# A change to a kernel

A Trainium2 kernel in raw Bass. Each change is traced through the code before it is run; then its result is given, and at the end why.

## The inputs

From the reference program:

~~~python
D_MODEL = 1024
BATCH = 1
SEQ = 512
DEPTH = 1
DEC_BATCH = 1
DEC_SEQ = 512
PAST_LEN = 128
MIX_WIDTH = D_MODEL
MLA_WIDTH = MIX_WIDTH // 2
POOL_WIDTH = MIX_WIDTH - MLA_WIDTH
N_HEADS = 8
QK_NOPE_DIM = 64
QK_ROPE_DIM = 32
QK_HEAD_DIM = QK_NOPE_DIM + QK_ROPE_DIM
V_HEAD_DIM = MLA_WIDTH // N_HEADS
Q_LORA_RANK = D_MODEL // 4
KV_LORA_RANK = D_MODEL // 8
ROPE_THETA = 10000.0
Q_BLOCK = 128
POOL_WINDOWS = (2, 4, 8, 16)
N_POOL_GROUPS = len(POOL_WINDOWS)
POOL_GROUP_DIM = POOL_WIDTH // N_POOL_GROUPS
IN_WIDTH = Q_LORA_RANK + KV_LORA_RANK + QK_ROPE_DIM + POOL_WIDTH
D_FF = 2816
CONV_WIDTH = 3
PLE_DIM = 256
EPS = 1e-6
kernel_name = 'hybrid_mla_pool_encoder'
_drawn_inputs = setup_inputs
def setup_inputs(seed: int = 0) -> dict:
    key = jax.random.key(seed)
    ks = jax.random.split(key, 24)
    f32 = jnp.float32
    def nrm(k, shape, fan_in):
        return jax.random.normal(k, shape, f32) * (fan_in ** -0.5)
    def gain(k, shape):
        return 1.0 + 0.05 * jax.random.normal(k, shape, f32)
    L = DEPTH
    return {
        'x_prompt': jax.random.normal(ks[0], (BATCH, SEQ, D_MODEL), f32),
        'x_sample': jax.random.normal(ks[1], (DEC_BATCH, DEC_SEQ, D_MODEL), f32),
        'p_prompt': jax.random.normal(ks[2], (DEPTH, BATCH, SEQ, PLE_DIM), f32),
        'p_sample': jax.random.normal(ks[3], (DEPTH, DEC_BATCH, DEC_SEQ, PLE_DIM), f32),
        'norm1': gain(ks[4], (L, D_MODEL)),
        'w_in': nrm(ks[5], (L, D_MODEL, IN_WIDTH), D_MODEL),
        'q_a_norm': gain(ks[6], (L, Q_LORA_RANK)),
        'w_q_b': nrm(ks[7], (L, Q_LORA_RANK, N_HEADS, QK_HEAD_DIM), Q_LORA_RANK),
        'kv_a_norm': gain(ks[8], (L, KV_LORA_RANK)),
        'w_kv_b': nrm(ks[9], (L, KV_LORA_RANK, N_HEADS, QK_NOPE_DIM + V_HEAD_DIM), KV_LORA_RANK),
        'pool_w': nrm(ks[10], (L, N_POOL_GROUPS, POOL_GROUP_DIM, POOL_GROUP_DIM), POOL_GROUP_DIM),
        'pool_scale': gain(ks[11], (L, POOL_WIDTH)),
        'w_out': nrm(ks[12], (L, MIX_WIDTH, D_MODEL), MIX_WIDTH),
        'norm2': gain(ks[13], (L, D_MODEL)),
        'w_up': nrm(ks[14], (L, D_MODEL, 2 * D_FF), D_MODEL),
        'conv_w': nrm(ks[15], (L, CONV_WIDTH, 2 * D_FF), CONV_WIDTH),
        'conv_b': 0.02 * jax.random.normal(ks[16], (L, 2 * D_FF), f32),
        'w_down': nrm(ks[17], (L, D_FF, D_MODEL), D_FF),
        'norm3': gain(ks[18], (L, D_MODEL)),
        'w_ple_gate': nrm(ks[19], (L, D_MODEL, D_MODEL), D_MODEL),
        'b_ple_gate': 0.02 * jax.random.normal(ks[20], (L, D_MODEL), f32),
        'w_ple_proj': nrm(ks[21], (L, PLE_DIM, D_MODEL), PLE_DIM),
        'final_norm': gain(ks[22], (D_MODEL,)),
    }
def setup_inputs(seed=0):
    import zlib
    import numpy as np
    out = dict(_drawn_inputs(seed))
    spreads = {}
    factors = {'q_a_norm': 8.0,
     'kv_a_norm': 8.0,
     'conv_b': 18.047,
     'norm3': 200.0,
     'b_ple_gate': 200.0,
     'pool_scale': 8.0,
     'norm2': 6.879,
     'p_prompt': 2.794,
     'p_sample': 2.796,
     'w_ple_gate': 3.976,
     'w_ple_proj': 2.785}
    for name, (base, spread) in spreads.items():
        noise = np.random.default_rng([zlib.crc32(name.encode()), seed]).standard_normal(out[name].shape)
        drawn = base * np.exp(spread * noise) if base else spread * noise
        out[name] = __import__('jax').numpy.asarray(drawn.astype(out[name].dtype))
    for name, factor in factors.items():
        out[name] = (out[name] * factor).astype(out[name].dtype)
    return out
~~~

## The kernel

This version passes the check below. Parts that the changes do not touch are left out, as marked.

~~~python
from contextlib import ExitStack
import numpy as np
import concourse.bass as bass
from concourse import mybir
F32 = mybir.dt.float32
F32R = mybir.dt.float32r
ACT = mybir.ActivationFunctionType
ALU = mybir.AluOpType
AX_X = mybir.AxisListType.X
P = 128
D = 1024
S = 512
NSEQ = 2
KT = D // P
TT = S // P
Q_RANK, KV_RANK, ROPE, NOPE, V_DIM, HEADS = 256, 128, 32, 64, 64, 8
HEAD = NOPE + ROPE
POOL_WINDOWS = (2, 4, 8, 16)
PAD = 8
UB = S + 2 * PAD
FF = 2816
FT = FF // P
NPAIR = FT // 2
EPS = 1e-6
N1 = 4 * 2 * FT
N2, N3, GQ = N1 + KT, N1 + 2 * KT, N1 + 3 * KT
GKV, PSC, BG = GQ + 2, GQ + 3, GQ + 7
# ... lines 28 to 34 stand in the diff
        def sb(name, shape, dt=F32):
            return ctx.enter_context(nc.sbuf_tensor(name, shape, dt))
        def sem(name):
            return ctx.enter_context(nc.semaphore(name))
        XT = sb("XT", [P, NSEQ * KT * S])
        XH = sb("XH", [P, NSEQ, KT, S], F32R)
        XL = sb("XL", [P, NSEQ, KT, S], F32R)
        xt = XT[:, :].rearrange("p (s k t) -> p s k t", s=NSEQ, k=KT)
        R = sb("R", [P, NSEQ, S])
        ident = sb("ident", [P, P])
        ones = sb("ones", [P, P])
        par = sb("par", [P, NPAR])
        WR = sb("WR", [P, 2, KT, P])
        WH = sb("WH", [P, 2, KT, P], F32R)
        WL = sb("WL", [P, 2, KT, P], F32R)
        diag = sb("diag", [P, TT, P])
        edge = sb("edge", [P, 4, 2 * PAD])
        V_COL, R_COL, SSX, NB, RS, RC, FS, FV, FR, HALF, CP = 0, 40, 80, 88, 92, 96, 100, 116, 124, 132, 140
        col = sb("col", [P, CP + 32])
        SF = sb("SF", [P, 5124])
        with ExitStack() as tail:
            TL = tail.enter_context(nc.sbuf_tensor("TL", [P, 4 * D], F32))
        GHL = sb("GHL", [P, 2, 2, NSEQ, S], F32R)
        WDHL = sb("WDHL", [P, 2, 2, D], F32R)
        CHL = sb("CHL", [P, 2, 3, NSEQ, S], F32R)
# ... lines 60 to 62 left out
        SQT = SF[:, 1028:1540]
# ... lines 64 to 73 left out
        QTMP = SQT
        QH, QL = GHL[:, 0], GHL[:, 1]
        KH = WDHL[:, 0].rearrange("p h (s t) -> p h s t", s=NSEQ)
# ... lines 77 to 86 stand in the diff
        PLH = WDHL[:, 0].rearrange("p k (a m) -> p a k m", m=P)
        PLL = WDHL[:, 1].rearrange("p k (a m) -> p a k m", m=P)
        PH, PL = CHL[:, 0], CHL[:, 1]
        gain_row = TL[:, 0:D]
# ... lines 91 to 96 stand in the diff
        win_in = [sem(f"win_in{i}") for i in range(2)]
# ... lines 98 to 104 stand in the diff
        w_hi, w_lo, rot_done = sem("w_hi"), sem("w_lo"), sem("rot_done")
        consts_set, par_tr, par_copied = sem("consts_set"), sem("par_tr"), sem("par_copied")
        x_tr, x_hi, x_split, x_sq = sem("x_tr"), sem("x_hi"), sem("x_split"), sem("x_sq")
        v_ready, col_ready, diag_ready, rb_ready = sem("v_ready"), sem("col_ready"), sem("diag_ready"), sem("rb_ready")
        r_copied, sq_ready, ss_ready = sem("r_copied"), sem("sq_ready"), sem("ss_ready")
        acc_ready, acc_free = sem("acc_ready"), sem("acc_free")
        kr_step, kr_ready, kr_hi, kr_done = sem("kr_step"), sem("kr_ready"), sem("kr_hi"), sem("kr_done")
# ... lines 112 to 117 left out
        k_hi, k_lo = sem("k_hi"), sem("k_lo")
        s_ready, max_ready, exp_done, rc_ready, p_norm = (sem(n) for n in (
            "s_ready", "max_ready", "exp_done", "rc_ready", "p_norm"))
        p_tr, pt_ready, o_ready, o_hi, o_lo = (sem(n) for n in ("p_tr", "pt_ready", "o_ready", "o_hi", "o_lo"))
        wo_ready, x2_ready, sq_mul, sq_sum = sem("wo_ready"), sem("x2_ready"), sem("sq_mul"), sem("sq_sum")
        sq_zero = sem("sq_zero")
        x2_hi, x2_lo = sem("x2_hi"), sem("x2_lo")
# ... lines 125 to 132 stand in the diff
            "gate_ready", "ple_ready", "gz_ready", "sig_ready", "gp_ready", "x4_ready"))
        f_tr, f_sq, f_sum, f_v, f_r, f_out = (sem(n) for n in ("f_tr", "f_sq", "f_sum", "f_v", "f_r", "f_out"))
        block = ctx.enter_context(nc.Block())
        def slot(n):
            return n % 2
        def f_bank(g):
            return ps[[2, 3, 6, 7, 2, 3, 6, 7, 2, 3, 6, 7, 0, 1, 4, 5][g]]
        def mm3(pe, out, wh, wl, xh, xl, first, last):
            pe.matmul(out, wh, xh, start=first, stop=False)
            pe.matmul(out, wh, xl, start=False, stop=False)
            return pe.matmul(out, wl, xh, start=False, stop=last)
        def split_w_hi(act, n, free, count, cols=KT, base=0):
# ... lines 145 to 147 left out
        def split_w_lo(dve, n, count, cols=KT, base=0):
            dve.wait_ge(w_hi, count + 1)
            dve.tensor_tensor(WL[:, slot(n), base:cols, :], WR[:, slot(n), base:cols, :],
                              WH[:, slot(n), base:cols, :].bitcast(F32), ALU.subtract).then_inc(w_lo, 1)
# ... lines 152 to 181 left out
        def wtile(v):
            return v.rearrange("(k p) m -> p k m", p=P)
        @block.sync
        def _(sp):
# ... lines 186 to 217 left out
            for s in range(NSEQ):
                if s == 0:
                    for n in range(T_OUT, T_OUT + 4):
                        sp.wait_ge(w_lo, n - 1)
                        sp.dma_start(WR[:, slot(n), :, :], wtile(w["w_out"][:, (n - T_OUT) * P:(n - T_OUT + 1) * P])).then_inc(ring_in[slot(n)], 16)
                    sp.wait_ge(o_lo, 2 * HEADS)
                    for q in range(4):
                        sp.dma_start(XT[:, q * 2048:(q + 1) * 2048], xt_dram[:, q * 2048:(q + 1) * 2048]).then_inc(xt_back[q], 16)
                with sp.Fori(0 if s else 2, KT // 2) as i:
                    for c in range(2):
# ... lines 228 to 281 stand in the diff
        @block.tensor
        def _(pe):
            def x_unit(u):
                s, f = divmod(u, KT)
# ... lines 286 to 302 left out
            def sums(bank, s):
                for t in range(TT):
                    ins = pe.matmul(ps[bank][:, s * TT + t:s * TT + t + 1], SQ[:, s, t * P:(t + 1) * P], ones[:, 0:1],
                                    start=True, stop=True)
                return ins
            def spread(q, bank):
                pe.wait_ge(diag_ready, q + 1)
                pe.matmul(ps[bank][:, :], ones[:, :], diag[:, :, :], start=True, stop=True).then_inc(rb_ready, 1)
# ... lines 311 to 475 left out
            def up(i, c, fresh=False, seqs=range(NSEQ)):
                n = T_UP + c
                pe.wait_ge(w_lo, i * 4 + (n + 1))
                for s in seqs:
                    if c >= 2:
                        pe.wait_ge(u_ready, i * 8 + 2 * (c - 2) + s + 1)
                    elif not fresh:
                        pe.wait_ge(u_ready, i * 8 + (2 * c + s - 3))
                    for k in range(KT):
                        if fresh and c == 0:
                            pe.wait_ge(x2_lo, s * KT + k + 1)
# ... lines 487 to 513 stand in the diff
                ins = sums(6, s)
            ins.then_inc(ss_ready, 1)
            up(0, 0, fresh=True, seqs=[1])
            spread(B_X2, 4)
# ... lines 518 to 564 stand in the diff
                    for h in range(2):
                        g = (s * TT + t) * 2 + h
                        if 4 <= g < 12:
                            pe.wait_ge(f_out, g - 3)
                        for f in range(4):
# ... lines 570 to 603 stand in the diff
        def _(act):
            small = [("norm1", 8), ("norm2", 8), ("norm3", 8), ("q_a_norm", 2), ("kv_a_norm", 1), ("pool_scale", 4),
                     ("b_ple_gate", 8)]
# ... lines 607 to 638 left out
            def copy_r(q, bank):
                act.wait_ge(rb_ready, q + 1)
                act.activation(R[:, q % 2, :], ps[bank][:, :], ACT.Copy).then_inc(r_copied, 1)
# ... lines 642 to 768 left out
            def ring_hi(n, more, free, count):
                act.wait_ge(ring_in[slot(n)], more * 8 + 16 * ((n - T_OUT) // 2 + 1))
                split_w_hi(act, n, free, count)
# ... lines 772 to 787 left out
            def convolve(i, c):
                f, val = divmod(c, 2)
                for s in range(NSEQ):
                    t, r = i * 8 + (2 * c + s), i * 4 + (2 * f + s)
                    act.wait_ge(u_ready, t + 1)
                    if val:
                        act.wait_ge(silu_done, r + 1)
                    elif f or not isinstance(i, int):
                        act.wait_ge(g_ready, r - 1)
                    tap, bias = (col[:, CP + 2 * (2 * q + val) + f:CP + 2 * (2 * q + val) + f + 1] for q in (1, 3))
                    act.activation(C[:, s, :], U[:, s, 1:S + 1], ACT.Identity, scale=tap, bias=bias).then_inc(tap1, 1)
                for s in range(NSEQ):
# ... lines 800 to 858 stand in the diff
                        g = 2 * t + h
                        act.wait_ge(f_tr, g + 1)
                        if g >= 2:
# ... lines 862 to 888 stand in the diff
            def f32(v):
                return v.bitcast(F32)
            dve.memset(ones[:, :], 1.0).then_inc(consts_set, 1)
            dve.memset(col[:, HALF:HALF + 8], -0.5).then_inc(consts_set, 1)
            dve.wait_ge(par_tr, 1)
            dve.tensor_copy(par[:, N1:NPAR], ps[7][:, 0:NPAR - N1]).then_inc(par_copied, 1)
# ... lines 895 to 910 left out
            def mean(out, total, n, done=None):
                dve.tensor_scalar(out, total, 1.0 / n, EPS, ALU.mult, ALU.add).then_inc(done, 1)
# ... lines 913 to 1116 left out
            def taps(i, c):
                f, val = divmod(c, 2)
                tap_l, tap_r = (col[:, CP + 2 * (2 * q + val) + f:CP + 2 * (2 * q + val) + f + 1] for q in (0, 2))
                for s in range(NSEQ):
                    t = i * 8 + (2 * c + s)
                    dve.wait_ge(tap1, t + 1)
                    dve.scalar_tensor_tensor(C[:, s, :], U[:, s, 0:S], tap_l, C[:, s, :], ALU.mult, ALU.add).then_inc(tap0, 1)
                for s in range(NSEQ):
                    t = i * 8 + (2 * c + s)
                    dve.wait_ge(tap0, t + 1)
                    dve.scalar_tensor_tensor(C[:, s, :], U[:, s, 2:S + 2], tap_r, C[:, s, :], ALU.mult, ALU.add).then_inc(conv_done, 1)
            def product(i, f):
                for s in range(NSEQ):
# ... lines 1130 to 1144 stand in the diff
                    for s in range(NSEQ):
                        if first and c == 0:
# ... lines 1147 to 1206 stand in the diff
                    dve.tensor_tensor(col[:, FV + t:FV + t + 1], col[:, FS + 2 * t:FS + 2 * t + 1],
                                      col[:, FS + 2 * t + 1:FS + 2 * t + 2], ALU.add).then_inc(f_sum, 1)
                    dve.wait_ge(f_sum, t + 1)
                    mean(col[:, FV + t:FV + t + 1], col[:, FV + t:FV + t + 1], D, f_v)
                stats(tiles[0])
                for t in tiles:
                    if t + 1 in tiles:
                        stats(t + 1)
                    dve.wait_ge(f_r, t + 1)
                    if t >= 3:
                        dve.wait_ge(out_done[t % 3], 16 * (t // 3))
                    for h in range(2):
                        cols = slice(h * S, (h + 1) * S)
                        dve.scalar_tensor_tensor(OT[:, t % 3, cols], f_bank(2 * t + h)[:, :],
# ... lines 1221 to 1251 stand in the diff
            def rot_columns(n, k):
                q = ROPE // 2
                pool.tensor_scalar(WR[:, slot(n), 0:k, HEAD:HEAD + q], WR[:, slot(n), 0:k, HEAD - q:HEAD], -1.0, 1.0,
                                   ALU.mult, ALU.mult).then_inc(rot_done, 1)
                pool.tensor_copy(WR[:, slot(n), 0:k, HEAD + q:P], WR[:, slot(n), 0:k, NOPE:NOPE + q]).then_inc(rot_done, 1)
            def root(q, n, count):
                pool.wait_ge(v_ready, count)
                pool.tensor_tensor(col[:, R_COL + 4 * q:R_COL + 4 * q + n], col[:, V_COL + 4 * q:V_COL + 4 * q + n],
                                   col[:, HALF:HALF + n], ALU.pow).then_inc(col_ready, 1)
# ... lines 1261 to 1316 left out
            with pool.Fori(1, NPAIR) as i:
                place_taps(i)
            pool.wait_ge(g_ready, 4 * NPAIR)
            pool.memset(SQ[:, :, :], 0.0).then_inc(sq_zero, 1)
            pool.wait_ge(sq_zero, 2)
            for k in range(NSEQ * KT):
                s = k // KT
# ... lines 1324 to 1331 stand in the diff
                                   ALU.pow).then_inc(f_r, 1)
_WEIGHTS = ["norm1", "w_in", "q_a_norm", "w_q_b", "kv_a_norm", "w_kv_b", "pool_w", "pool_scale", "w_out", "norm2",
            "w_up", "conv_w", "conv_b", "w_down", "norm3", "w_ple_gate", "b_ple_gate", "w_ple_proj", "final_norm"]
def _constants():
    inv = 1.0 / (10000.0 ** (np.arange(0, ROPE, 2, dtype=np.float32) / ROPE))
    ang = np.arange(S, dtype=np.float32)[:, None] * inv[None, :]
    emb = np.concatenate([ang, ang], axis=-1).T
    cos, sin = np.cos(emb).astype(np.float32), np.sin(emb).astype(np.float32)
    scale = np.float32(HEAD ** -0.5)
# ... lines 1341 to 1356 left out
    p_in = [dram(n, np.asarray(inputs[n])[0, 0]) for n in ("p_prompt", "p_sample")]
# ... lines 1358 to 1363 left out
~~~

## The check

Each version is built for the chip and then run in the instruction-level simulator with its race detector on. The run must end, and the outputs must be finite and agree with the reference within bounds. A version can fail by a data race, a semaphore race, a deadlock, NaN or inf, wrong values, a read of memory that it has not written, or a refusal by the build. The simulator fills memory that was never written with NaN and refuses most reads of bytes that still belong to an earlier tile. The race detector takes semaphore waits and drains, with what follows from them, as order. Queue order serves between TensorE's matmuls and transposes, except in the row-tile case below; on another engine it does not order a compute instruction's write after an earlier compute instruction's read, whatever the distance. It also counts as data races, when nothing orders them, two engines on one PSUM bank and 32-partition quadrant, reads included; two matmuls from different row tiles of one tiling mode into one bank and quadrant; and two Pool instructions in which different Q7 cores both read or both write the same 16 partitions, the cores being counted from each operand's start partition. A wait on an engine's compute instruction covers its earlier compute instructions. Most reads of SBUF or PSUM bytes last written under another tensor's name are refused, padding included.

## Change 1, to the kernel above

~~~diff
--- before.py
+++ after.py
@@ -28,7 +28,8 @@
 NPAR = BG + KT
 T_IN, T_POOL, T_ATT, T_OUT = 0, 8, 9, 17
 T_UP = T_OUT + NSEQ * KT
-T_GATE = T_UP + 4 * NPAIR
+T_DN = T_UP + 4 * NPAIR
+T_GATE = T_DN + NSEQ * FT
 B_X, B_KV, B_Q, B_X2, B_X3 = 0, 2, 4, 6, 8
 def encoder(nc, x, p_in, w, y, consts):
     with ExitStack() as ctx:
@@ -77,10 +78,11 @@
         KL = WDHL[:, 1].rearrange("p h (s t) -> p h s t", s=NSEQ)
         U = SF[:, 0:1028].rearrange("p (s t) -> p s t", s=NSEQ)
         C = SF[:, 1028:2052].rearrange("p (s t) -> p s t", s=NSEQ)
-        SG = SF[:, 2052:3076].rearrange("p (s t) -> p s t", s=NSEQ)
-        WDR = SF[:, 3076:5124].rearrange("p (k m) -> p k m", k=2)
-        sq3 = [SQT, SF[:, 1540:2052]]
-        ptok = SF[:, 2052:3076].rearrange("p (t d) -> p t d", t=TT)
+        SG = SF[:, 2052:4100].rearrange("p (f s t) -> p f s t", f=2, s=NSEQ)
+        GR = SF[:, 4100:5124].rearrange("p (a t) -> p a t", a=2)
+        GH, GL = GHL[:, 0, :, 0, :], GHL[:, 1, :, 0, :]
+        sq3 = [SF[:, 2052:2564], SF[:, 2564:3076]]
+        ptok = TL[:, 0:2048].rearrange("p (s t d) -> p s t d", s=NSEQ, t=TT)
         PLR = SF[:, 3076:3588].rearrange("p (a k m) -> p a k m", a=2, k=2)
         GZ = SF[:, 3588:4612].rearrange("p (a t) -> p a t", a=2)
         GS = [SF[:, 4612:5124], SF[:, 1540:2052]]
@@ -91,6 +93,7 @@
         OT = TL[:, D:4 * D].rearrange("p (a d) -> p a d", a=3)
         ps = [ctx.enter_context(nc.psum_tensor(f"ps{b}", [P, 512], F32)) for b in range(8)]
         xt_dram = nc.dram_tensor("xt_scratch", (P, NSEQ * KT * S), F32, kind="Internal").ap()
+        g_dram = nc.dram_tensor("g_scratch", (P, FT * NSEQ * S), F32, kind="Internal").ap()
         ident_in, gains_in, taps_in, tabs_in, edge_in, row_in = (sem(n) for n in (
             "ident_in", "gains_in", "taps_in", "tabs_in", "edge_in", "row_in"))
         x_in = [sem(f"x_in{i}") for i in range(2 * TT)]
@@ -98,7 +101,9 @@
         ring_in = [sem(f"ring_in{i}") for i in range(2)]
         poolw_in, wq_in, wkv_in = sem("poolw_in"), sem("wq_in"), sem("wkv_in")
         ple_in = [sem(f"ple_in{i}") for i in range(2)]
-        wd_in, p_in_sem = sem("wd_in"), sem("p_tokens_in")
+        p_in_sem = sem("p_tokens_in")
+        g_out = [sem(f"g_out{i}") for i in range(2)]
+        g_in = [sem(f"g_in{i}") for i in range(2)]
         xt_spilled = [sem(f"xt_spilled{i}") for i in range(2)]
         xt_back = [sem(f"xt_back{i}") for i in range(4)]
         out_done = [sem(f"out_done{i}") for i in range(3)]
@@ -125,8 +130,7 @@
         up_ready, u_ready, tap1, tap0, conv_done, silu_done, g_ready = (sem(n) for n in (
             "up_ready", "u_ready", "tap1", "tap0", "conv_done", "silu_done", "g_ready"))
         cp_ready, u_pads = sem("cp_ready"), sem("u_pads")
-        g_hi, g_lo, wd_hi, wd_lo, dn_ready, dn_free = (sem(n) for n in (
-            "g_hi", "g_lo", "wd_hi", "wd_lo", "dn_ready", "dn_free"))
+        g_hi, g_lo, dn_tile, dn_ready, dn_free = (sem(n) for n in ("g_hi", "g_lo", "dn_tile", "dn_ready", "dn_free"))
         x3_hi, x3_lo, x3_sq, p_tr_ready, p_hi, p_lo = (sem(n) for n in ("x3_hi", "x3_lo", "x3_sq", "p_tr_ready", "p_hi", "p_lo"))
         pl_hi, pl_lo = sem("pl_hi"), sem("pl_lo")
         gate_ready, ple_ready, gz_ready, sig_ready, gp_ready, x4_ready = (sem(n) for n in (
@@ -228,54 +232,76 @@
                         n = T_OUT + s * KT + c
                         sp.wait_ge(w_lo, i * 2 + (n - 1))
                         sp.dma_start(WR[:, slot(n), :, :], wtile(w["w_out"][:, bass.ds(i * P * 2 + c * P, P)])).then_inc(ring_in[slot(n)], 16)
-            def load_pair(i, first=False):
-                for c in range(4):
-                    n = T_UP + c
-                    f = (c // 2) * P + (c % 2) * FF
-                    sp.wait_ge(w_lo, i * 4 + (n - 1))
-                    sp.dma_start(WR[:, slot(n), :, :], wtile(w["w_up"][:, bass.ds(i * 2 * P + f, P)])).then_inc(ring_in[slot(n)], 16)
-                    if c == 1:
-                        if not first:
-                            sp.wait_ge(wd_lo, i)
-                        sp.dma_start(WDR, w["w_down"][bass.ds(i * 2 * P, 2 * P), :].rearrange("(k p) m -> p k m", p=P)).then_inc(wd_in, 16)
-            load_pair(0, first=True)
+            sp.dma_start(ptok[:, 0], p_in[0].rearrange("(t p) d -> p t d", p=P)).then_inc(p_in_sem, 16)
+            sp.dma_start(ptok[:, 1], p_in[1].rearrange("(t p) d -> p t d", p=P)).then_inc(p_in_sem, 16)
+            def load_up(i, c):
+                n = T_UP + c
+                f = (c // 2) * P + (c % 2) * FF
+                sp.wait_ge(w_lo, i * 4 + (n - 1))
+                sp.dma_start(WR[:, slot(n), :, :], wtile(w["w_up"][:, bass.ds(i * 2 * P + f, P)])).then_inc(ring_in[slot(n)], 16)
+            def store_g(i, f):
+                sp.wait_ge(g_ready, i * 4 + (2 * f + 2))
+                sp.dma_start(g_dram[:, bass.ds(i * 4 * S + f * 2 * S, 2 * S)],
+                             SG[:, f].rearrange("p s t -> p (s t)")).then_inc(g_out[f], 16)
+            for c in range(4):
+                load_up(0, c)
             with sp.Fori(1, NPAIR) as i:
-                load_pair(i)
+                load_up(i, 0)
+                store_g(i - 1, 0)
+                load_up(i, 1)
+                load_up(i, 2)
+                store_g(i - 1, 1)
+                load_up(i, 3)
+            def load_down(s, k, c):
+                j = s * FT + c
+                sp.wait_ge(w_lo, k + (T_DN + j - 1))
+                sp.dma_start(WR[:, slot(T_DN + j), :, :],
+                             w["w_down"][bass.ds(k * P + c * P, P), :].rearrange("p (a m) -> p a m", m=P)).then_inc(ring_in[slot(T_DN + j)], 16)
+            def load_g(s, k, c, first=False):
+                j = s * FT + c
+                if not first:
+                    sp.wait_ge(g_lo, k + (j - 1))
+                sp.dma_start(GR[:, slot(j), :], g_dram[:, bass.ds(k * 2 * S + (c * 2 * S + s * S), S)]).then_inc(g_in[slot(j)], 16)
+            load_down(0, 0, 0)
+            store_g(NPAIR - 1, 0)
+            load_down(0, 0, 1)
+            for c in range(2):
+                sp.wait_ge(g_out[c], 16)
+                load_g(0, 0, c, first=True)
+            load_down(0, 0, 2)
+            load_down(0, 0, 3)
+            store_g(NPAIR - 1, 1)
+            load_g(0, 0, 2)
+            load_g(0, 0, 3)
+            for c in range(2):
+                sp.wait_ge(g_out[c], 16 * NPAIR)
+            for s in range(NSEQ):
+                with sp.Fori(0 if s else 2, FT // 2) as q:
+                    for c in range(2):
+                        load_down(s, q * 2, c)
+                        load_g(s, q * 2, c)
             def store(s):
                 for t in range(TT):
                     g = s * TT + t
                     sp.wait_ge(f_out, 2 * (g + 1))
                     sp.dma_start(y[s][t * P:(t + 1) * P, :], OT[:, g % 3, :]).then_inc(out_done[g % 3], 16)
-            for s in range(NSEQ):
-                def gate_load(i, c):
-                    n = T_GATE + s * KT + c
-                    sp.wait_ge(w_lo, i * 2 + (n - 1))
-                    sp.dma_start(WR[:, slot(n), :, :], wtile(w["w_ple_gate"][:, bass.ds(i * P * 2 + c * P, P)])).then_inc(ring_in[slot(n)], 16)
-                def ple_load(i, c):
-                    sp.dma_start(PLR[:, c], wtile(w["w_ple_proj"][:, bass.ds(i * P * 2 + c * P, P)])).then_inc(ple_in[c], 16)
-                if s == 0:
-                    gate_load(0, 0)
-                    gate_load(0, 1)
-                    sp.wait_ge(wd_lo, NPAIR)
-                    ple_load(0, 0)
-                    ple_load(0, 1)
-                    sp.wait_ge(g_lo, 4 * NPAIR)
-                else:
-                    sp.wait_ge(p_tr_ready, 2)
-                sp.dma_start(ptok, p_in[s].rearrange("(t p) d -> p t d", p=P)).then_inc(p_in_sem, 16)
-                def both_loads(i):
-                    for c in range(2):
-                        gate_load(i, c)
-                        sp.wait_ge(pl_lo, i * 2 + (s * KT + c - 1))
-                        ple_load(i, c)
-                with sp.Fori(1 - s, KT // 2 - s) as i:
-                    both_loads(i)
-                if s == 0:
-                    sp.wait_ge(dn_ready, 16 * NPAIR)
+            def gate_load(k):
+                m, n = k % KT, T_GATE + k
+                sp.wait_ge(w_lo, n - 1)
+                sp.dma_start(WR[:, slot(n), :, :], wtile(w["w_ple_gate"][:, m * P:(m + 1) * P])).then_inc(ring_in[slot(n)], 16)
+            def ple_load(k):
+                m = k % KT
+                if k >= 2:
+                    sp.wait_ge(pl_lo, k - 1)
+                sp.dma_start(PLR[:, k % 2], wtile(w["w_ple_proj"][:, m * P:(m + 1) * P])).then_inc(ple_in[k % 2], 16)
+            for k in range(NSEQ * KT):
+                gate_load(k)
+                ple_load(k)
+                if k == KT:
+                    sp.wait_ge(dn_ready, 8 * NSEQ)
                     sp.dma_start(gain_row, w["final_norm"].partition_broadcast(P)).then_inc(row_in, 16)
-                else:
+                if k == NSEQ * KT - 3:
                     store(0)
-                    both_loads(KT // 2 - 1)
             store(1)
             for a in range(3):
                 sp.wait_ge(out_done[a], 16 * ((NSEQ * TT + 2 - a) // 3))
@@ -487,27 +513,25 @@
                         ins = mm3(pe, ps[2 * (c % 2) + s][:, :], WH[:, slot(n), k, :], WL[:, slot(n), k, :],
                                   XH[:, s, k, :], XL[:, s, k, :], k == 0, k == KT - 1)
                     ins.then_inc(up_ready, 1)
-            def down(i, s, last=False):
-                def half(m, k):
-                    ms = slice(m * P, (m + 1) * P)
-                    return mm3(pe, ps[4 + (s * KT + m) % 4][:, :], WDHL[:, 0, k, ms], WDHL[:, 1, k, ms],
-                               GHL[:, 0, k, s, :], GHL[:, 1, k, s, :], k == 0, k == 1)
-                begun = 0
-                if s == 0:
-                    pe.wait_ge(wd_lo, i + 1)
+            def turn_p(s):
+                pe.wait_ge(p_in_sem, 16 * (s + 1))
+                for k in range(2):
+                    for t in range(TT):
+                        ins = pe.transpose(ps[4 + 2 * s + k][:, t * P:(t + 1) * P], ptok[:, s, t, k * P:(k + 1) * P], ident[:, :])
+                    ins.then_inc(p_tr_ready, 1)
+            def down(s, q, c, first=False, last=False):
+                j = s * FT + c
+                pe.wait_ge(w_lo, q + (T_DN + j + 1))
+                pe.wait_ge(g_lo, q + (j + 1))
+                for m in range(KT):
+                    if first and s:
+                        pe.wait_ge(dn_free, m + 1)
+                    ins = mm3(pe, ps[m][:, :], WH[:, slot(T_DN + j), m, :], WL[:, slot(T_DN + j), m, :],
+                              GH[:, slot(j), :], GL[:, slot(j), :], first, last)
                     if last:
-                        pe.wait_ge(g_lo, i * 4 + 2)
-                        begun = 4
-                        for m in range(begun):
-                            half(m, 0)
-                    pe.wait_ge(g_lo, i * 4 + 4)
-                for m in range(KT):
-                    g = s * KT + m
-                    if g >= 4:
-                        pe.wait_ge(dn_free, i * 16 + g - 3)
-                    if m >= begun:
-                        half(m, 0)
-                    half(m, 1).then_inc(dn_ready, 1)
+                        ins.then_inc(dn_ready, 1)
+                if not last:
+                    ins.then_inc(dn_tile, 1)
             up(0, 0, fresh=True, seqs=[0])
             pe.wait_ge(sq_sum, 16)
             for s in range(NSEQ):
@@ -518,47 +542,46 @@
             up(0, 1, fresh=True, seqs=[0])
             spread(B_X2 + 1, 5)
             up(0, 1, fresh=True, seqs=[1])
+            pe.wait_ge(r_copied, 4)
+            turn_p(0)
+            turn_p(1)
             up(0, 2)
             up(0, 3)
-            with pe.Fori(0, NPAIR // 2) as j:
-                for i in (j * 2 + 1, j * 2 + 2):
-                    up(i, 0)
-                    up(i, 1)
-                    down(i - 1, 0)
-                    down(i - 1, 1)
-                    up(i, 2)
-                    up(i, 3)
-            def turn_p(s):
-                pe.wait_ge(p_in_sem, 16 * (s + 1))
-                for k in range(2):
-                    if s == 1:
-                        pe.wait_ge(p_lo, k + 1)
-                    for t in range(TT):
-                        ins = pe.transpose(ps[2 + k][:, t * P:(t + 1) * P], ptok[:, t, k * P:(k + 1) * P], ident[:, :])
-                    ins.then_inc(p_tr_ready, 1)
-            down(NPAIR - 1, 0, last=True)
+            with pe.Fori(1, NPAIR) as i:
+                for c in range(4):
+                    up(i, c)
             pe.wait_ge(u_ready, 8 * NPAIR)
-            turn_p(0)
-            down(NPAIR - 1, 1)
-            def gate(s, i, c):
-                n = T_GATE + s * KT + c
-                pe.wait_ge(w_lo, i * 2 + (n + 1))
-                if not isinstance(i, int) or i > 0 or s:
-                    pe.wait_ge(gz_ready, i * 2 + (s * KT + c - 1))
-                for k in range(KT):
-                    if s == 0 and isinstance(i, int) and i == 0 and c == 0:
-                        pe.wait_ge(x3_lo, k + 1)
-                    ins = mm3(pe, ps[c][:, :], WH[:, slot(n), k, :], WL[:, slot(n), k, :],
-                              XH[:, s, k, :], XL[:, s, k, :], k == 0, k == KT - 1)
+            pe.wait_ge(p_lo, 4)
+            for s in range(NSEQ):
+                down(s, 0, 0, first=True)
+                down(s, 0, 1)
+                with pe.Fori(1, FT // 2 - 1) as q:
+                    down(s, q * 2, 0)
+                    down(s, q * 2, 1)
+                down(s, 0, FT - 2)
+                down(s, 0, FT - 1, last=True)
+            def gate(k):
+                s, m = divmod(k, KT)
+                n, c = T_GATE + k, k % 2
+                pe.wait_ge(w_lo, n + 1)
+                if k >= 2:
+                    pe.wait_ge(gz_ready, k - 1)
+                else:
+                    pe.wait_ge(dn_free, KT + c + 1)
+                for a in range(KT):
+                    if m == 0:
+                        pe.wait_ge(x3_lo, s * KT + a + 1)
+                    ins = mm3(pe, ps[c][:, :], WH[:, slot(n), a, :], WL[:, slot(n), a, :],
+                              XH[:, s, a, :], XL[:, s, a, :], a == 0, a == KT - 1)
                 ins.then_inc(gate_ready, 1)
-                pe.wait_ge(pl_lo, i * 2 + (s * KT + c + 1))
-                if isinstance(i, int) and i == 0 and c == 0:
-                    pe.wait_ge(p_lo, 2 * s + 2)
-                if not isinstance(i, int) or i > 0 or s:
-                    pe.wait_ge(gp_ready, i * 2 + (s * KT + c - 1))
-                for k in range(2):
-                    ins = mm3(pe, ps[4 + c][:, :], PLH[:, c, k, :], PLL[:, c, k, :],
-                              PH[:, k, s, :], PL[:, k, s, :], k == 0, k == 1)
+                pe.wait_ge(pl_lo, k + 1)
+                if k >= 2:
+                    pe.wait_ge(gp_ready, k - 1)
+                else:
+                    pe.wait_ge(dn_free, KT + 4 + c + 1)
+                for a in range(2):
+                    ins = mm3(pe, ps[4 + c][:, :], PLH[:, c, a, :], PLL[:, c, a, :],
+                              PH[:, a, s, :], PL[:, a, s, :], a == 0, a == 1)
                 ins.then_inc(ple_ready, 1)
             def turn_x4(s, tiles=range(TT)):
                 for t in tiles:
@@ -570,34 +593,29 @@
                             ins = pe.transpose(f_bank(g)[:, f * P:(f + 1) * P],
                                                xt[:, s, 4 * h + f, t * P:(t + 1) * P], ident[:, :])
                         ins.then_inc(f_tr, 1)
-            for s in range(NSEQ):
-                if s == 0:
-                    pe.wait_ge(dn_free, 16 * NPAIR)
-                    pe.wait_ge(sq_sum, 16 + KT)
-                    sums(6, 0).then_inc(ss_ready, 1)
-                else:
-                    pe.wait_ge(x3_lo, 2 * KT)
-                    turn_p(1)
-                gate(s, 0, 0)
-                if s == 0:
-                    spread(B_X3, 7)
-                    pe.wait_ge(v_ready, 5)
-                    pe.wait_ge(sq_sum, 16 + 2 * KT)
-                    sums(6, 1).then_inc(ss_ready, 1)
-                gate(s, 0, 1)
-                if s == 0:
-                    pe.wait_ge(r_copied, 5)
-                    spread(B_X3 + 1, 7)
-                if s == 1:
-                    pe.wait_ge(r_copied, 6)
-                    pe.wait_ge(x4_ready, KT)
-                    turn_x4(0, [0, 1])
-                    gate(1, 1, 0)
-                    gate(1, 1, 1)
-                    turn_x4(0, [2, 3])
-                with pe.Fori(1 + s, KT // 2) as i:
-                    gate(s, i, 0)
-                    gate(s, i, 1)
+            pe.wait_ge(dn_free, KT + 3)
+            pe.wait_ge(sq_sum, 16 + KT)
+            sums(2, 0).then_inc(ss_ready, 1)
+            gate(0)
+            pe.wait_ge(dn_free, 2 * KT)
+            spread(B_X3, 3)
+            for k in range(1, KT):
+                gate(k)
+            pe.wait_ge(v_ready, 5)
+            pe.wait_ge(sq_sum, 16 + 2 * KT)
+            sums(2, 1).then_inc(ss_ready, 1)
+            gate(KT)
+            pe.wait_ge(r_copied, 5)
+            spread(B_X3 + 1, 3)
+            gate(KT + 1)
+            pe.wait_ge(r_copied, 6)
+            pe.wait_ge(x4_ready, KT)
+            turn_x4(0, [0, 1])
+            gate(KT + 2)
+            gate(KT + 3)
+            turn_x4(0, [2, 3])
+            for k in range(KT + 4, 2 * KT):
+                gate(k)
             pe.wait_ge(x4_ready, 2 * KT)
             turn_x4(1)
         @block.scalar
@@ -800,59 +818,71 @@
                     t, r = i * 8 + (2 * c + s), i * 4 + (2 * f + s)
                     if not val:
                         act.wait_ge(conv_done, t + 1)
-                        if f or not isinstance(i, int):
-                            act.wait_ge(g_lo, r - 1)
-                        act.activation(SG[:, s, :], C[:, s, :], ACT.Silu).then_inc(silu_done, 1)
-            def g_split(i, f):
-                for s in range(NSEQ):
-                    act.wait_ge(g_ready, i * 4 + (2 * f + s + 1))
-                    act.activation(GHL[:, 0, f, s, :], SG[:, s, :], ACT.Copy).then_inc(g_hi, 1)
+                        if s == 0 and not isinstance(i, int):
+                            act.wait_ge(g_out[f], i * 16)
+                        act.activation(SG[:, f, s, :], C[:, s, :], ACT.Silu).then_inc(silu_done, 1)
             def mlp(i):
                 act.wait_ge(cp_ready, i + 1)
                 convolve(i, 0)
                 ring_hi(T_UP + 2, i * 4, up_ready, i * 8 + 2)
                 convolve(i, 1)
                 ring_hi(T_UP + 3, i * 4, up_ready, i * 8 + 4)
-                act.wait_ge(dn_ready, i * 16)
-                g_split(i, 0)
-                act.wait_ge(wd_in, i * 16 + 16)
-                act.activation(WDHL[:, 0, :, :], WDR, ACT.Copy).then_inc(wd_hi, 1)
                 convolve(i, 2)
                 ring_hi(T_UP + 4, i * 4, up_ready, i * 8 + 6)
                 convolve(i, 3)
                 ring_hi(T_UP + 5, i * 4, up_ready, i * 8 + 8)
-                g_split(i, 1)
             mlp(0)
+            for s in range(NSEQ):
+                for k in range(2):
+                    act.wait_ge(p_tr_ready, 2 * s + k + 1)
+                    act.activation(PH[:, k, s, :], ps[4 + 2 * s + k][:, :], ACT.Copy).then_inc(p_hi, 1)
             with act.Fori(1, NPAIR) as i:
                 mlp(i)
-            def p_split(s):
-                for k in range(2):
-                    act.wait_ge(p_tr_ready, 2 * s + k + 1)
-                    act.activation(PH[:, k, s, :], ps[2 + k][:, :], ACT.Copy).then_inc(p_hi, 1)
-            for s in range(NSEQ):
-                for m in range(KT):
-                    act.wait_ge(dn_free, 16 * (NPAIR - 1) + s * KT + m + 1)
-                    act.activation(XH[:, s, m, :], xt[:, s, m, :], ACT.Copy,
-                                   scale=par[:, N3 + m:N3 + m + 1]).then_inc(x3_hi, 1)
-                    if s * KT + m >= 2:
-                        act.wait_ge(sq_sum, 16 + s * KT + m - 1)
-                    act.activation(sq3[m % 2], xt[:, s, m, :], ACT.Square).then_inc(x3_sq, 1)
-                if s == 0:
-                    p_split(0)
-            def ple_hi(i, c, free, count):
-                act.wait_ge(ple_in[c], i * 16 + 16)
+            def g_split(q, j):
+                act.wait_ge(g_in[slot(j)], q * 8 + 16 * (j // 2 + 1))
+                act.activation(GH[:, slot(j), :], GR[:, slot(j), :], ACT.Copy).then_inc(g_hi, 1)
+            def x3_hi_of(k):
+                s, m = divmod(k, KT)
+                act.wait_ge(dn_free, k + 1)
+                act.activation(XH[:, s, m, :], xt[:, s, m, :], ACT.Copy,
+                               scale=par[:, N3 + m:N3 + m + 1]).then_inc(x3_hi, 1)
+                if k >= 2:
+                    act.wait_ge(sq_sum, 16 + k - 1)
+                act.activation(sq3[m % 2], xt[:, s, m, :], ACT.Square).then_inc(x3_sq, 1)
+            def down(s, q, k):
+                j = s * FT + k
+                ring_hi(T_DN + j + 2, q, dn_tile, q + (s * (FT - 1) + k + 1))
+                g_split(q, j + 2)
+            g_split(0, 0)
+            g_split(0, 1)
+            with act.Fori(0, FT // 2 - 1) as q:
+                down(0, q * 2, 0)
+                down(0, q * 2, 1)
+            down(0, 0, FT - 2)
+            ring_hi(T_DN + FT + 1, 0, dn_ready, KT)
+            g_split(0, FT + 1)
+            for k in range(KT):
+                down(1, 0, k)
+                x3_hi_of(k)
+            with act.Fori(KT // 2, FT // 2 - 1) as q:
+                down(1, q * 2, 0)
+                down(1, q * 2, 1)
+            ring_hi(T_GATE, 0, dn_tile, 2 * (FT - 1))
+            ring_hi(T_GATE + 1, 0, dn_ready, 2 * KT)
+            def ple_hi(k, free, count):
+                act.wait_ge(ple_in[k % 2], 16 * (k // 2 + 1))
                 act.wait_ge(free, count)
-                act.activation(PLH[:, c], PLR[:, c], ACT.Copy).then_inc(pl_hi, 1)
-            def gate(s, i, c, more=True):
-                k = s * KT + c
-                if more:
-                    ring_hi(T_GATE + k + 2, i * 2, gate_ready, i * 2 + (k + 1))
-                act.wait_ge(gz_ready, i * 2 + (k + 1))
-                if s or not isinstance(i, int):
-                    act.wait_ge(x4_ready, i * 2 + (k - 1))
-                act.activation(GS[c], GZ[:, c, :], ACT.Sigmoid, bias=par[:, bass.ds(i * 2 + (BG + c), 1)]).then_inc(sig_ready, 1)
-                if more:
-                    ple_hi(i + (s * KT // 2 + 1), c, ple_ready, i * 2 + (k + 1))
+                act.activation(PLH[:, k % 2], PLR[:, k % 2], ACT.Copy).then_inc(pl_hi, 1)
+            def gate(k):
+                m = k % KT
+                if k + 2 < 2 * KT:
+                    ring_hi(T_GATE + k + 2, 0, gate_ready, k + 1)
+                act.wait_ge(gz_ready, k + 1)
+                if k >= 2:
+                    act.wait_ge(x4_ready, k - 1)
+                act.activation(GS[k % 2], GZ[:, k % 2, :], ACT.Sigmoid, bias=par[:, BG + m:BG + m + 1]).then_inc(sig_ready, 1)
+                if k + 2 < 2 * KT:
+                    ple_hi(k + 2, ple_ready, k + 1)
             def finish(tiles):
                 for t in tiles:
                     for h in range(2):
@@ -862,27 +892,21 @@
                             act.wait_ge(f_sq, g - 1)
                         act.activation(SQ[:, h, :], f_bank(g)[:, :], ACT.Square,
                                        accum_out=col[:, FS + g:FS + g + 1]).then_inc(f_sq, 1)
-            for c in range(2):
-                ple_hi(0, c, dn_ready, 16 * NPAIR)
-            for s in range(NSEQ):
-                if s == 1:
-                    p_split(1)
-                if s == 0:
-                    copy_r(B_X3, 7)
-                gate(s, 0, 0)
-                gate(s, 0, 1)
-                if s == 0:
-                    copy_r(B_X3 + 1, 7)
-                if s == 1:
-                    finish([0, 1])
-                    gate(1, 1, 0)
-                    gate(1, 1, 1)
-                    finish([2, 3])
-                with act.Fori(1 + s, KT // 2 - s) as i:
-                    gate(s, i, 0)
-                    gate(s, i, 1)
-            for c in range(2):
-                gate(1, KT // 2 - 1, c, more=False)
+            for k in range(2):
+                ple_hi(k, dn_ready, 2 * KT)
+            copy_r(B_X3, 3)
+            for k in range(KT):
+                x3_hi_of(KT + k)
+                gate(k)
+            copy_r(B_X3 + 1, 3)
+            gate(KT)
+            gate(KT + 1)
+            finish([0, 1])
+            gate(KT + 2)
+            gate(KT + 3)
+            finish([2, 3])
+            for k in range(KT + 4, 2 * KT):
+                gate(k)
             finish(range(TT, 2 * TT))
         @block.vector
         def _(dve):
@@ -1130,15 +1154,7 @@
                     r = i * 4 + (2 * f + s)
                     dve.wait_ge(silu_done, r + 1)
                     dve.wait_ge(conv_done, i * 8 + (2 * (2 * f + 1) + s + 1))
-                    dve.tensor_tensor(SG[:, s, :], SG[:, s, :], C[:, s, :], ALU.mult).then_inc(g_ready, 1)
-            def g_lows(i, f):
-                for s in range(NSEQ):
-                    dve.wait_ge(g_hi, i * 4 + (2 * f + s + 1))
-                    dve.tensor_tensor(GHL[:, 1, f, s, :], SG[:, s, :], f32(GHL[:, 0, f, s, :]), ALU.subtract).then_inc(g_lo, 1)
-            def add_down(i, s, m):
-                g = s * KT + m
-                dve.wait_ge(dn_ready, i * 16 + (g + 1))
-                dve.tensor_tensor(xt[:, s, m, :], xt[:, s, m, :], ps[4 + g % 4][:, :], ALU.add).then_inc(dn_free, 1)
+                    dve.tensor_tensor(SG[:, f, s, :], SG[:, f, s, :], C[:, s, :], ALU.mult).then_inc(g_ready, 1)
             def mlp(i, first):
                 for c in range(4):
                     f, val = divmod(c, 2)
@@ -1147,60 +1163,74 @@
                             dve.wait_ge(r_copied, s + 3)
                         scaled(i, c, s)
                     taps(i, c)
-                    if c == 1 and not first:
-                        add_down(i - 1, 0, 0)
-                        add_down(i - 1, 0, 1)
                     if val:
                         product(i, f)
                     split_w_lo(dve, T_UP + c + 2, i * 4 + (T_UP + c + 2))
-                    if c == 1:
-                        if not first:
-                            for g in range(2, NSEQ * KT):
-                                add_down(i - 1, g // KT, g % KT)
-                        g_lows(i, 0)
-                        dve.wait_ge(wd_hi, i + 1)
-                        dve.tensor_tensor(WDHL[:, 1, :, :], WDR, f32(WDHL[:, 0, :, :]), ALU.subtract).then_inc(wd_lo, 1)
-                    if c == 3:
-                        g_lows(i, 1)
             dve.wait_ge(u_pads, 1)
             mlp(0, True)
+            for s in range(NSEQ):
+                for k in range(2):
+                    dve.wait_ge(p_hi, 2 * s + k + 1)
+                    dve.tensor_tensor(PL[:, k, s, :], ps[4 + 2 * s + k][:, :], f32(PH[:, k, s, :]), ALU.subtract).then_inc(p_lo, 1)
             with dve.Fori(1, NPAIR) as i:
                 mlp(i, False)
-            def p_lows(s):
-                for k in range(2):
-                    dve.wait_ge(p_hi, 2 * s + k + 1)
-                    dve.tensor_tensor(PL[:, k, s, :], ps[2 + k][:, :], f32(PH[:, k, s, :]), ALU.subtract).then_inc(p_lo, 1)
+            def g_low(q, j):
+                dve.wait_ge(g_hi, q + (j + 1))
+                dve.tensor_tensor(GL[:, slot(j), :], GR[:, slot(j), :], f32(GH[:, slot(j), :]), ALU.subtract).then_inc(g_lo, 1)
+            def down_lows(q, j):
+                split_w_lo(dve, T_DN + j, q + (T_DN + j))
+                g_low(q, j)
+            def add_down(k):
+                s, m = divmod(k, KT)
+                dve.wait_ge(dn_ready, k + 1)
+                dve.tensor_tensor(xt[:, s, m, :], xt[:, s, m, :], ps[m][:, :], ALU.add).then_inc(dn_free, 1)
             def x3_low(k):
                 s, m = divmod(k, KT)
                 dve.wait_ge(x3_hi, k + 1)
                 dve.scalar_tensor_tensor(XL[:, s, m, :], xt[:, s, m, :], par[:, N3 + m:N3 + m + 1], f32(XH[:, s, m, :]),
                                          ALU.mult, ALU.subtract).then_inc(x3_lo, 1)
-            for k in range(2 * KT):
-                add_down(NPAIR - 1, k // KT, k % KT)
-                if k:
-                    x3_low(k - 1)
-                if k == KT:
-                    p_lows(0)
-            x3_low(2 * KT - 1)
-            def ple_low(i, c):
-                dve.wait_ge(pl_hi, i * 2 + (c + 1))
-                dve.tensor_tensor(PLL[:, c], PLR[:, c], f32(PLH[:, c]), ALU.subtract).then_inc(pl_lo, 1)
-            def gate(s, i, c, more=True):
-                k = s * KT + c
-                m = i * 2 + c
-                dve.wait_ge(gate_ready, i * 2 + (k + 1))
-                if s or not isinstance(i, int):
-                    dve.wait_ge(sig_ready, i * 2 + (k - 1))
+            g_low(0, 0)
+            g_low(0, 1)
+            with dve.Fori(1, FT // 2) as q:
+                down_lows(q * 2, 0)
+                down_lows(q * 2, 1)
+            add_down(0)
+            add_down(1)
+            down_lows(0, FT)
+            for m in range(2, KT):
+                add_down(m)
+            down_lows(0, FT + 1)
+            for k in range(KT):
+                down_lows(0, FT + k + 2)
+                x3_low(k)
+            with dve.Fori(KT // 2 + 1, FT // 2) as q:
+                down_lows(q * 2, FT)
+                down_lows(q * 2, FT + 1)
+            split_w_lo(dve, T_GATE, T_GATE)
+            for m in range(2):
+                add_down(KT + m)
+            split_w_lo(dve, T_GATE + 1, T_GATE + 1)
+            for m in range(2, KT):
+                add_down(KT + m)
+            def ple_low(k):
+                dve.wait_ge(pl_hi, k + 1)
+                dve.tensor_tensor(PLL[:, k % 2], PLR[:, k % 2], f32(PLH[:, k % 2]), ALU.subtract).then_inc(pl_lo, 1)
+            def gate(k):
+                s, m = divmod(k, KT)
+                c = k % 2
+                dve.wait_ge(gate_ready, k + 1)
+                if k >= 2:
+                    dve.wait_ge(sig_ready, k - 1)
                 dve.tensor_tensor(GZ[:, c, :], ps[c][:, :], R[:, s, :], ALU.mult).then_inc(gz_ready, 1)
-                if more:
-                    split_w_lo(dve, T_GATE + k + 2, i * 2 + (T_GATE + k + 2))
-                dve.wait_ge(ple_ready, i * 2 + (k + 1))
-                dve.wait_ge(sig_ready, i * 2 + (k + 1))
+                if k + 2 < 2 * KT:
+                    split_w_lo(dve, T_GATE + k + 2, T_GATE + k + 2)
+                dve.wait_ge(ple_ready, k + 1)
+                dve.wait_ge(sig_ready, k + 1)
                 dve.tensor_tensor(GS[c], ps[4 + c][:, :], GS[c], ALU.mult).then_inc(gp_ready, 1)
-                dve.wait_ge(gp_ready, i * 2 + (k + 1))
-                dve.tensor_tensor(xt[:, s, bass.ds(m, 1), :], xt[:, s, bass.ds(m, 1), :], GS[c], ALU.add).then_inc(x4_ready, 1)
-                if more:
-                    ple_low(i + (s * KT // 2 + 1), c)
+                dve.wait_ge(gp_ready, k + 1)
+                dve.tensor_tensor(xt[:, s, m, :], xt[:, s, m, :], GS[c], ALU.add).then_inc(x4_ready, 1)
+                if k + 2 < 2 * KT:
+                    ple_low(k + 2)
             def finish(tiles):
                 def stats(t):
                     dve.wait_ge(f_sq, 2 * t + 2)
@@ -1221,31 +1251,26 @@
                                                  col[:, FR + t:FR + t + 1], gain_row[:, cols], ALU.mult, ALU.mult).then_inc(f_out, 1)
             def norm3(s):
                 dve.wait_ge(ss_ready, 4 + s)
-                mean(col[:, V_COL + 32 + 4 * s:V_COL + 36 + 4 * s], ps[6][:, 4 * s:4 * s + 4], D, v_ready)
+                mean(col[:, V_COL + 32 + 4 * s:V_COL + 36 + 4 * s], ps[2][:, 4 * s:4 * s + 4], D, v_ready)
                 diagonal(B_X3 + s, 5 + s)
-            for c in range(2):
-                ple_low(0, c)
-            for s in range(NSEQ):
-                if s == 1:
-                    p_lows(1)
-                if s == 0:
-                    norm3(0)
-                dve.wait_ge(r_copied, 5 + s)
-                gate(s, 0, 0)
-                if s == 0:
-                    norm3(1)
-                gate(s, 0, 1)
-                if s == 1:
-                    dve.wait_ge(row_in, 16)
-                    finish([0, 1])
-                    gate(1, 1, 0)
-                    gate(1, 1, 1)
-                    finish([2, 3])
-                with dve.Fori(1 + s, KT // 2 - s) as i:
-                    gate(s, i, 0)
-                    gate(s, i, 1)
-            for c in range(2):
-                gate(1, KT // 2 - 1, c, more=False)
+            for k in range(2):
+                ple_low(k)
+            norm3(0)
+            dve.wait_ge(r_copied, 5)
+            for k in range(KT):
+                x3_low(KT + k)
+                gate(k)
+            norm3(1)
+            dve.wait_ge(r_copied, 6)
+            gate(KT)
+            gate(KT + 1)
+            dve.wait_ge(row_in, 16)
+            finish([0, 1])
+            gate(KT + 2)
+            gate(KT + 3)
+            finish([2, 3])
+            for k in range(KT + 4, 2 * KT):
+                gate(k)
             finish(range(TT, 2 * TT))
         @block.gpsimd
         def _(pool):
@@ -1324,8 +1349,8 @@
                 pool.wait_ge(x3_sq, k + 1)
                 pool.tensor_tensor(SQ[:, s, :], SQ[:, s, :], sq3[k % 2], ALU.add).then_inc(sq_sum, 1)
                 pool.wait_ge(sq_sum, 16 + k + 1)
-            root(B_X3, 4, 5)
-            root(B_X3 + 1, 4, 6)
+                if k % KT == KT - 1:
+                    root(B_X3 + s, 4, 5 + s)
             for t in range(NSEQ * TT):
                 pool.wait_ge(f_v, t + 1)
                 pool.tensor_tensor(col[:, FR + t:FR + t + 1], col[:, FV + t:FV + t + 1], col[:, HALF:HALF + 1],
~~~

### Trace

1. Hunks in order.
- Tile numbers: T_DN = 33+44 = 77, T_GATE = 77+44 = 121.
- Views: SG is SF 2052:4100 and GR is SF 4100:5124. GH/GL are parts of GHL. sq3 is SF 2052:3076. ptok is TL 0:2048.
- New DRAM tensor g_dram. Semaphores g_out[2], g_in[2] and dn_tile are added; wd_* is dropped.
- SP: both ptok loads are issued early, then stores of g, down weights through the ring, g reloads and unrolled gate loads.
- PE: turn_p moves to banks 4 to 7. down accumulates 22 tiles in eight banks. sums uses bank 2 and spread bank 3.
- ACT: silu gate, p split, g_split, x3 and gates. DVE: the matching lows and adds. Pool: root moves inside the loop.

2. Does ptok overwrite live bytes? TL is 4096 floats and GHL reuses its place, so ptok lies on QH. SP has passed `sp.wait_ge(o_lo, 2 * HEADS)`, behind all attention output. ptok is written and read under TL. ACT writes GH only after `act.wait_ge(p_tr_ready, 2 * s + k + 1)` has reached 4, so the transposes have read it.

3. Does PE know which ptok half has landed? SP issues `sp.dma_start(ptok[:, 0], ...).then_inc(p_in_sem, 16)` and directly after it `sp.dma_start(ptok[:, 1], ...).then_inc(p_in_sem, 16)`, with no wait between them. PE waits in turn_p(0) with `pe.wait_ge(p_in_sem, 16 * (s + 1))`, that is 16, then transposes ptok[:, 0]. Both loads can be in flight, 16 increments each on one semaphore. The Trainium skill's DMA page says completion is not FIFO per issuing engine and that two DMAs in flight sharing a semaphore can satisfy the first wait before the first has landed. The removed code had `sp.wait_ge(p_tr_ready, 2)` before the second load; that wait has gone.

4. Could another wait order the first load before the read? PE's wait before turn_p(0) is `r_copied` 4, which comes from the norm chain and depends on no ptok load. Later SP waits use w_lo, g_ready, g_out and others; none uses p_in_sem. Only the 16 guards it, and either DMA's increments can meet it. turn_p(1) waits 32, the total, which is sound; turn_p(0) is not.

5. Are the banks of turn_p free? Spreads used 4 and 5, copied by r_copied 4; sums used 6, read on the way to those copies. Writes of 4 to 7 by PE, reads by ACT after p_tr_ready and by DVE after p_hi follow one another. `pe.wait_ge(p_lo, 4)` precedes down.

6. Is g_out open to the same fault? store_g(i, f) waits g_ready, whose silu waited `g_out[f], i * 16`. So store i is issued after store i-1 completed: first wait 16, middle trip i=5 wait 80, last 160. Only one store per f is in flight. The prologue wait of 16 is met by the first store alone.

7. Do g reloads read finished stores? load_g(0,0,0) and (0,0,1) read tiles (0,0) and (0,1), covered by the waits of 16. Tiles 2 and 3 follow store_g(10,1), whose g_ready 44 lies behind g_out[1] 160; store_g(10,0) likewise is behind g_out[0] 160. From tile 4 on, both waits of 176 hold. Columns: tile 2i+f starts at i*2048+f*1024, and load_g takes k*1024+c*1024+s*512, the same layout.

8. Ring and g slots. For load j on a slot, SP waits g_lo j-1, so tile j-2 is split. g_in per slot reaches 16*(j//2+1): j=0 gives 16, j=22 gives 192, j=43 gives 352. ring_hi for n=79 wants 16*32; slot 1 has received 17,19,...,79, which is 32 loads. ACT prepares tiles 2 to 21 in its Fori, then 22 and 23, then 24 to 31, then 32 to 43; DVE's lows cover the same sets.

9. Does dn_tile count correctly? It steps 21 times per s. ACT for s=0 waits k+1; tile 23 uses dn_ready 8 as tile 21 has no dn_tile. For s=1 it waits 22+k; T_GATE waits 42 and T_GATE+1 waits dn_ready 16. WH and GH are thus free when rewritten.

10. Can DVE and PE lock at the s boundary? Tile 22 needs w_lo and g_lo, which come after add_down 0 and 1 and, for bank m, `dn_free` m+1. DVE's adds need only dn_ready 1 to 8, already produced by tile 21. Tile 23's lows follow add_down(7). There is no cycle.

11. Reused SF bytes. sq3 lies on SG[:,0]; ACT has waited a g_in whose load followed g_out 176. PLR and GZ slot 0 lie on SG[:,1], behind the same stores. GZ slot 1 lies on GR slot 0; DVE waits gate_ready, behind PE's g_lo 44. SQ's definition is left out, so its place is not judged.

12. Tail. sums in bank 2 waits dn_free 11 and spread in bank 3 waits 16. gate(0) waits 9 and 13 for banks 0 and 4. Pool's root at k=7 waits v_ready 5 from norm3(0), which needs sq_sum only up to 24. For s=1, sums waits sq_sum 32, fed by x3_hi_of(8) to (15) before gates 0 to 7 on ACT. bank 3 is rewritten after r_copied 5. gain_row overwrites GH only after dn_ready 16. store(0) at k=13 comes after load 13, which gate(11) needs. These close.

13. Weighing: only p_in_sem stays open. On every schedule both loads are unordered and the wait of 16 can be met by either one's increments. The resulting possible early read of ptok[:, 0] is the consequence, but the wait itself is met first by a check on semaphores. The forecast is a semaphore race at turn_p(0), with a pass only if back-to-back DMAs of one queue were taken as ordered.

Verdict before the run: it fails with a semaphore race (chance of passing: 18 in 100).

### Result

The version passed the check. It also gave the right result on a Trainium2 chip.

## Why change 1 passed

A near version failed with a data race:

~~~text
RaceCondition: Single-core race (core 0)
WRITE(WR) without proper synchronization with prior op WRITE(WR) that updates ring_in0 to 480, but this WRITE only waited on ring_in0 >= 464. Both are SDMA packets (numbered per (queue, engine) ring, over the whole run, in the order their producers registered them): prior is packets on HWDGE queue of SP (qSPDynamicHW) engines 0,1,2,3,4,5,6,7,8,9,10,11,12,13,14,15 (#120 on engine 0); current is packets on HWDGE queue of SP (qSPDynamicHW) engines 0,1,2,3,4,5,6,7,8,9,10,11,12,13,14,15 (#121 on engine 0): same ring (engine 0), but no packet from #120 up to (not including) #121 carries DMB or WB, a [cut]
[cut]
~~~

From that version to this one:

~~~diff
--- before.py
+++ after.py
@@ -256,5 +256,5 @@
                 j = s * FT + c
                 sp.wait_ge(w_lo, k + (T_DN + j - 1))
-                sp.dma_start(WR[:, slot(j), :, :],
+                sp.dma_start(WR[:, slot(T_DN + j), :, :],
                              w["w_down"][bass.ds(k * P + c * P, P), :].rearrange("p (a m) -> p a m", m=P)).then_inc(ring_in[slot(T_DN + j)], 16)
             def load_g(s, k, c, first=False):
@@ -527,5 +527,5 @@
                     if first and s:
                         pe.wait_ge(dn_free, m + 1)
-                    ins = mm3(pe, ps[m][:, :], WH[:, slot(j), m, :], WL[:, slot(j), m, :],
+                    ins = mm3(pe, ps[m][:, :], WH[:, slot(T_DN + j), m, :], WL[:, slot(T_DN + j), m, :],
                               GH[:, slot(j), :], GL[:, slot(j), :], first, last)
                     if last:
@@ -1350,6 +1350,6 @@
                 pool.tensor_tensor(SQ[:, s, :], SQ[:, s, :], sq3[k % 2], ALU.add).then_inc(sq_sum, 1)
                 pool.wait_ge(sq_sum, 16 + k + 1)
-            root(B_X3, 4, 5)
-            root(B_X3 + 1, 4, 6)
+                if k % KT == KT - 1:
+                    root(B_X3 + s, 4, 5 + s)
             for t in range(NSEQ * TT):
                 pool.wait_ge(f_v, t + 1)
~~~

T_DN is 33 + 44 = 77, odd, so `slot(j)` and `slot(T_DN + j)` always differ. This version loads `WR[:, slot(T_DN + j), :, :]`, matching `ring_in[slot(T_DN + j)]`, the splits and the matmul operands.

The near version sent tile 77 to slot 0. Tile 76 was still landing there: its increment takes ring_in0 to 16*((76-17)//2+1) = 480. The wait `w_lo` >= 76 covers tile 75, hence tile 74 and ring_in0 464. The message gives exactly 480 and 464, and the two writes are #120 and #121 of one ring; the load SP issues next after tile 76 is tile 77, so that is the pair. With the right slot, the same wait frees tile 75's buffer. The Pool hunk of the same diff is not what the message reports. It moves the first root ahead of the second sequence's sums, which need `x3_sq` 9 to 16; ACT gives those only after `copy_r(B_X3, 3)`, which needs that root through `norm3(0)` and the spread, so both roots after the loop would close a cycle of waits.

The shared `p_in_sem` also holds. SP issues both ptok loads before `load_up(0, c)`. Before turn_p(0), PE runs `up(0, 0, ...)`, whose `w_lo` wait of 34 needs tile 33's ring load. The DMA skill page says the increment lands only after every earlier write from that SDMA engine, and a 128-partition transfer uses all 16. Tile 33's full count therefore implies that both halves and their increments landed, making the wait of 16 redundant. Part of tile 33's split chain is left out; this ordering is derived from the page, and the pass agrees with it.

The trace in hindsight. Step 4 went wrong. It said of later waits that "none uses p_in_sem" and concluded "Only the 16 guards it". It searched for waits naming that semaphore and never followed the ring load issued after the ptok loads. The printed `pe.wait_ge(w_lo, i * 4 + (n + 1))` gives 34 for `up(0, 0, ...)` and 35 for `up(0, 1, ...)`, both ahead of turn_p(0). Step 3's page warning was quoted correctly, but it concerns a wait that can pass on mixed increments; here all 32 are already in. Steps 4 and 13 dropped the page's strongly ordered increment.

Step 8 counted ring increments correctly (32 for tile 79) but never compared the slot in the load's destination with the slot of its semaphore, which is the near version's fault. `T_DN = T_UP + 4 * NPAIR` gives 77 and shows the parity matters.

To carry over. When a new stream joins a two-slot ring, check the parity of its base and that load destination, semaphore, splits and matmul operands use one index. Before calling a shared DMA semaphore a race, see whether the consumer already waits on a later DMA of the same queue that uses all the same SDMA engines.
